# A change to a kernel

A Trainium2 kernel in raw Bass. Each change is traced through the code before it is run; then its result is given, and at the end why.

## The inputs

From the reference program:

~~~python
D_MODEL = 1024
BATCH = 1
SEQ = 1024
DEPTH = 1
BRANCH_WIDTH = D_MODEL // 2
N_BRANCHES = 4
CHUNK = 64
CONV_WIDTH = 4
NORM_EPS = 1e-6
HGRN_HEADS = 4
HGRN_EXPAND = BRANCH_WIDTH // HGRN_HEADS
HGRN_FDIM = HGRN_HEADS * HGRN_EXPAND
HGRN_VDIM = BRANCH_WIDTH
HGRN_VHEAD = HGRN_VDIM // HGRN_HEADS
SSD_DINNER = BRANCH_WIDTH
SSD_HEADDIM = 64
SSD_HEADS = SSD_DINNER // SSD_HEADDIM
SSD_GROUPS = 2
SSD_HPG = SSD_HEADS // SSD_GROUPS
SSD_STATE = 64
SSD_CONV_DIM = SSD_DINNER + 2 * SSD_GROUPS * SSD_STATE
GLA_HEADS = 4
GLA_KDIM = BRANCH_WIDTH // 2
GLA_VDIM = BRANCH_WIDTH
GLA_HEAD_K = GLA_KDIM // GLA_HEADS
GLA_HEAD_V = GLA_VDIM // GLA_HEADS
GLA_GATE_RANK = 16
GLA_GATE_NORMALIZER = 16.0
LRU_WIDTH = BRANCH_WIDTH
LRU_BLOCKS = 8
LRU_BLOCK = LRU_WIDTH // LRU_BLOCKS
LRU_C = 8.0
D_FF = ((8 * D_MODEL // 3 + 255) // 256) * 256
D_IN = sum(IN_SPLITS)
F32 = jnp.float32
_first_inputs = first_inputs
_narrow_inputs = first_inputs
DEPTH_2 = 2
D_HEAD = 64
GRID_W = 64
def setup_inputs(seed=0):
    out = dict(first_inputs(seed))
    for name, value in second_inputs(seed + 1).items():
        if name != "x":
            out[name + "_2"] = value
    return out
def setup_inputs(seed=0):
    import zlib
    import numpy as np
    out = dict(_drawn_inputs(seed))
    spreads = {}
    factors = {'gla_gate_b': 3.336,
     'lru_ba': 8.0,
     'lru_bx': 5.877,
     'norm_e_2': 3.571,
     'gq_a_2': 8.0,
     'gk_a_2': 8.0,
     'rpb_a_2': 4.7,
     'gq_b_2': 8.0,
     'gk_b_2': 8.0,
     'g_cq_2': 8.0,
     'g_ckv_2': 7.996,
     'gq_c_2': 8.0,
     'gk_c_2': 8.0,
     'gq_d_2': 21.64,
     'lam_q1_2': 16.159,
     'lam_k1_2': 34.712,
     'lam_k2_2': 42.564,
     'gk_d_2': 8.0,
     'g_sub_d_2': 8.0}
    for name, (base, spread) in spreads.items():
        noise = np.random.default_rng([zlib.crc32(name.encode()), seed]).standard_normal(out[name].shape)
        drawn = base * np.exp(spread * noise) if base else spread * noise
        out[name] = __import__('jax').numpy.asarray(drawn.astype(out[name].dtype))
    for name, factor in factors.items():
        out[name] = (out[name] * factor).astype(out[name].dtype)
    return out
~~~

## The kernel

This version passes the check below. Parts that the changes do not touch are left out, as marked.

~~~python
from contextlib import ExitStack
import math
import numpy as np
# ... lines 4 to 9 stand in the diff
AX = mybir.AxisListType
P = 128
D = 1024
L = 1024
KD = D // P
NT = L // P
EPS = 1e-6
HQ, HF, HI, HG = 0, 512, 1024, 1536
SZ, SX, SDT = 2048, 2560, 3328
GQ, GK, GV, GG, GLR = 3336, 3592, 3848, 4360, 4872
LX, LG, MG = 4888, 5400, 5912
DFF = 2816
NF = DFF // P
EQA, EKA, EVA, EQB, EKB, EVB, EG = 0, 512, 1024, 1536, 2048, 2176, 2304
OCQ, OCKV, OKPE, OQD, OKD, OVD, OG = 0, 256, 384, 416, 928, 1440, 1952
# ... lines 25 to 37 left out
NPAR = _at
# ... lines 39 to 44 left out
def build(nc, a):
# ... lines 46 to 55 stand in the diff
        SM = sb("SM", [P, 40])
        PS = [ctx.enter_context(nc.psum_tensor(f"ps{i}", [P, L], F32)) for i in range(4)]
        def sem(name):
            return ctx.enter_context(nc.semaphore(name))
        s_cst_in = sem("cst_in")
        s_dve_step = sem("dve_step")
        s_act_step = sem("act_step")
# ... lines 63 to 68 stand in the diff
        s_dt_done = sem("dt_done")
# ... lines 70 to 90 left out
        s_bd_zero = sem("bd_zero")
        s_bd_in = sem("bd_in")
# ... lines 93 to 95 left out
        s_lsp_in = sem("lsp_in")
# ... lines 97 to 99 left out
        s_tab_in = sem("tab_in")
# ... lines 101 to 113 left out
        filled = [ctx.enter_context(nc.semaphore(f"filled{i}")) for i in range(4)]
        freed = [ctx.enter_context(nc.semaphore(f"freed{i}")) for i in range(4)]
        w_in = [ctx.enter_context(nc.semaphore(f"w_in{i}")) for i in range(4)]
        def A(i):
            return AR[:, i, :]
        def par(name, j=0, p=P):
            c = PC[name] + j
            return PAR[0:p, c:c + 1]
# ... lines 122 to 125 left out
        MSKF = MSK[:, :, :].rearrange("p a b -> p (a b)").bitcast(F32)
        epsc = CST[:, CEPS:CEPS + 1]
        def tt(ap):
# ... lines 129 to 140 stand in the diff
            for _ in main:
                next(side, None)
            for _ in side:
# ... lines 144 to 153 left out
        win, wbr, wout, wfi, wfo = a["w_in"][0], a["w_branch"][0], a["w_out"][0], a["w_ffn_in"][0], a["w_ffn_out"][0]
        wie, woe, wio, woo = a["w_in_e_2"][0], a["w_out_e_2"][0], a["w_in_o_2"][0], a["w_out_o_2"][0]
        wcq, wckv = a["w_cq_b_2"][0], a["w_ckv_b_2"][0]
        def cols(w, c0, m=P, k0=0, nk=8):
            return w[k0 * P:(k0 + nk) * P, c0:c0 + m].rearrange("(k p) c -> p k c", p=P)
        @block.tensor
        def _(pe):
            def opn(name):
                n = njobs[0]
                njobs[0] += 1
                assert name not in J, name
                J[name] = n
                return PS[n % 4], n
# ... lines 167 to 186 stand in the diff
                pe.wait_ge(freed[n % 4], n // 4)
                for t in range(NT):
                    mm = pe.transpose(pt[:, t * P:t * P + P], src[:, t * P:t * P + P], IDENT)
                mm.then_inc(filled[n % 4], 1)
            def reduce_job(name, mat, srcs, m=P):
                pt, n = opn(name)
                pe.wait_ge(freed[n % 4], n // 4)
                for h in range(2):
                    for i, s in enumerate(srcs):
                        mm = pe.matmul(pt[0:m, h * 512:h * 512 + 512], mat, s[0:m, h * 512:h * 512 + 512],
                                       start=i == 0, stop=i == len(srcs) - 1)
                mm.then_inc(filled[n % 4], 1)
# ... lines 199 to 206 stand in the diff
                if n >= 4:
                    pe.wait_ge(freed[n % 4], n // 4)
                for t in range(NT):
                    mm = pe.transpose(pt[:, t * P:t * P + P], AR[:, t, f * P:f * P + P], IDENT)
# ... lines 211 to 220 stand in the diff
                    pe.wait_ge(s_dt_done, 1)
                    pt, n = opn(("dtt",))
                    pe.wait_ge(freed[n % 4], n // 4)
                    for i, src in enumerate((A(0), A(2))):
# ... lines 225 to 291 left out
                    reduce_job(("yn", f // 2), cm("o256"), [A(12), A(14)])
# ... lines 293 to 315 stand in the diff
                pe.wait_ge(freed[bank(("q", u))], turn(("q", u)))
# ... lines 317 to 345 left out
                for hh in range(nh):
# ... lines 347 to 355 left out
                    mm.then_inc(filled[n % 4], 1)
# ... lines 357 to 364 stand in the diff
                    pt, n = opn((nm, f))
                    pe.wait_ge(freed[n % 4], n // 4)
                    for h in range(2):
                        mm = pe.matmul(pt[:, h * 512:h * 512 + 512], A(20)[:, (i * 4 + f) * P:(i * 4 + f) * P + P],
# ... lines 369 to 375 stand in the diff
                assert nj % 4 == 0 and nwt % 4 == 0
                J[name] = n0
                body = []
# ... lines 379 to 413 stand in the diff
                run(name, 2, [([(lambda i, j=j, k0=k0: (w, j * P, i, 4, k0), nk) for k0, nk in chunks], rhs)
# ... lines 415 to 422 stand in the diff
            proj("ffn_out", wfo, lambda k: A(k), [(0, 8), (8, 8), (16, 6)], hidden)
            norm(2)
            def headnorm(i, name, mat, src, m=P):
                reduce_job(("hn", i), mat, [src], m)
# ... lines 427 to 435 left out
            def hn(name, mat, m=P):
                pe.wait_ge(freed[bank(name)], turn(name))
# ... lines 438 to 483 stand in the diff
                gemm(("qc", h), cols(wcq, h * 96, 96, nk=2), rhs=lambda k: A(18 + k), m=96, nk=2)
# ... lines 485 to 491 stand in the diff
                yield
# ... lines 493 to 498 left out
                if h % 2 == 0:
                    p = h // 2
                    src = wckv.rearrange("k (h c) -> k h c", c=128)[:, 2 * p:2 * p + 2, 64:128]
                    gemm(("vc", p), src, rhs=lambda k: A(28), nk=1)
                yield
                if h % 2 == 0:
                    pe.wait_ge(freed[bank(("vc", p))], turn(("vc", p)))
                    transposes(("vct", p), A(27))
# ... lines 507 to 528 stand in the diff
                nu = len(units)
                base = cnt["unit"]
                nm = 2 if kind == "D" else 1
                for s in range(nu + LAG + 1 + (3 if kind == "D" else 0)):
# ... lines 533 to 651 left out
        def _(sp):
            sp.dma_start(CST[:, :], a["cst"]).then_inc(s_cst_in, 16)
            sp.dma_start(PAR[:, :], a["par"]).then_inc(s_cst_in, 16)
# ... lines 655 to 658 left out
            def load(w, src, m, kp, nk, dup):
                dst = WR[:, w % 4]
                if len(src.shape) == 2:
                    dst = dst[0:kp, 0, 0:m]
                elif src.shape[1] == 2 and src.shape[2] == 64:
                    dst = dst[:, 0, :].rearrange("p (h c) -> p h c", h=2)
                elif dup:
                    dst = dst.rearrange("p k (two c) -> p k two c", two=2)[:, 0:nk, 0, :]
                    sp.dma_start(dst, src).then_inc(w_dup, 16)
                    dst = WR[:, w % 4].rearrange("p k (two c) -> p k two c", two=2)[:, 0:nk, 1, :]
                    sp.wait_ge(w_dup, 16 * (dups[0] + 1))
                    dups[0] += 1
                else:
                    dst = dst[:, 0:nk, 0:m]
                sp.dma_start(dst, src).then_inc(w_in[w % 4], 16)
# ... lines 674 to 680 stand in the diff
                    def issue(i, kk, prev):
                        src, _, nk = body[kk]
                        wm, c0, ii, step, k0 = src(i)
# ... lines 684 to 690 left out
                        sp.dma_start(WR[:, (w + kk) % 4, 0:nk, :], ap).then_inc(w_in[(w + kk) % 4], 16)
# ... lines 692 to 703 left out
                else:
                    src, n, m, kp, nk, dup = e
# ... lines 706 to 712 left out
        def _(act):
            done = {}
# ... lines 715 to 730 stand in the diff
                    act.wait_ge(freed[n % 4], n // 4 + 1)
# ... lines 732 to 741 left out
            act.activation(SM[0:8, 0:1], par("alog", 0, 8), ACT.Exp).then_inc(s_nega, 1)
# ... lines 743 to 752 left out
            for k in range(6):
# ... lines 754 to 760 stand in the diff
                act.wait_ge(freed[bank(("sx", k))], turn(("sx", k)))
# ... lines 762 to 809 left out
            for u in range(6):
# ... lines 811 to 875 left out
                for hh in range(nh):
# ... lines 877 to 880 left out
                    act.activation(A(24), t[:, :], ACT.Copy).then_inc(s_act_step, 1)
# ... lines 882 to 891 left out
# ... lines 892 to 898 stand in the diff
                act.activation(A(16), PS[bank(("lx", k))][:, :], ACT.Copy)\
                    .then_inc(freed[bank(("lx", k))], 1)
                act.wait_ge(freed[bank(("lx", k))], turn(("lx", k)))
                act.wait_ge(filled[bank(("lg", k))], turn(("lg", k)))
                act.activation(A(23), PS[bank(("lg", k))][:, :], ACT.Gelu_apprx_tanh)\
                    .then_inc(freed[bank(("lg", k))], 1)
                act.wait_ge(freed[bank(("lg", k))], turn(("lg", k)))
# ... lines 906 to 921 left out
            n0 = J["merge"]
# ... lines 923 to 931 left out
# ... lines 932 to 940 stand in the diff
# ... lines 941 to 944 left out
# ... lines 945 to 956 stand in the diff
# ... lines 957 to 959 left out
                act.activation(dst[0:m, :], t[0:m, :], ACT.Copy).then_inc(s_act_step, 1)
# ... lines 961 to 971 left out
            def to_sbuf(name):
                act.wait_ge(filled[bank(name)], turn(name))
                act.activation(A(27), PS[bank(name)][:, :], ACT.Copy).then_inc(freed[bank(name)], 1)
                act.wait_ge(freed[bank(name)], turn(name))
            def to_tokens(name, dst):
                act.wait_ge(filled[bank(name)], turn(name))
                act.activation(dst, PS[bank(name)][:, :], ACT.Copy).then_inc(freed[bank(name)], 1)
# ... lines 979 to 1029 left out
            def prep_c0():
                tables(1)
                act.wait_ge(s_hn_done, cnt["hn"])
                for j in range(2):
                    act.wait_ge(filled[bank(("cq", j))], turn(("cq", j)))
                    t = PS[bank(("cq", j))]
                    act.activation(A(18 + j), t[:, :], ACT.Copy).then_inc(s_act_step, 1)
                    act.wait_ge(s_act_step, tick(s_act_step))
                    act.activation(A(22 + 2 * j), t[:, :], ACT.Square)\
                        .then_inc(freed[bank(("cq", j))], 1)
                    act.wait_ge(freed[bank(("cq", j))], turn(("cq", j)))
                root()
# ... lines 1042 to 1048 stand in the diff
            def prep_c(h):
# ... lines 1050 to 1062 left out
                act.activation(kt[0:64, :], t[0:64, :], ACT.Copy).then_inc(s_act_step, 1)
# ... lines 1064 to 1067 left out
                act.activation(kt[64:96, :], MSKF[64:96, :], ACT.Copy).then_inc(s_act_step, 1)
                act.wait_ge(s_act_step, tick(s_act_step))
                act.activation(A(22)[64:96, :], MSKF[64:96, :], ACT.Square).then_inc(s_kraw, 1)
# ... lines 1071 to 1164 left out
            weave(att_a(), chain(8, prep_a(1), prep_a(2), prep_a(3)))
# ... lines 1166 to 1173 stand in the diff
            act.wait_ge(freed[bank(("lam",))], turn(("lam",)))
            weave(prep_c0(), ())
            weave(prep_c(0), ())
# ... lines 1177 to 1182 stand in the diff
                    .then_inc(freed[bank(("out", t))], 1)
# ... lines 1184 to 1187 left out
        def _(v):
            done = {}
            def tick(sem):
                done[sem.name] = done.get(sem.name, 0) + 1
                return done[sem.name]
            def TT(o, x, y, op):
                return v.tensor_tensor(o, x, y, op)
# ... lines 1195 to 1198 left out
            def STT(o, x, s, y, op0, op1):
                return v.scalar_tensor_tensor(out=o, in0=x, scalar=s, in1=y, op0=op0, op1=op1)
            def add_square(i, k):
# ... lines 1202 to 1213 stand in the diff
                if then is not None:
                    add_square(then, KD - 1)
# ... lines 1216 to 1221 stand in the diff
                    if k >= 2:
                        add_square(i, k - 1)
                add_square(i, KD - 1)
            def conv(src, dst, w, nf, fi, b):
                TS(dst, src, par(w, 3 * nf + fi), par(b, fi), ALU.mult, ALU.add).then_inc(s_dve_step, 1)
                v.wait_ge(s_dve_step, tick(s_dve_step))
                for s in (1, 2, 3):
                    STT(dst[:, s:L], src[:, 0:L - s], par(w, (3 - s) * nf + fi), dst[:, s:L], ALU.mult, ALU.add).then_inc((s_conv if s == 3 else s_dve_step), 1)
# ... lines 1230 to 1236 stand in the diff
            for k in range(6):
                v.wait_ge(freed[bank(("sx", k))], turn(("sx", k)))
                conv(A(25 + k % 2), A(8 + k), "scw", 6, k, "scb")
            v.wait_ge(s_dt_ln, 1)
            STT(A(0)[0:8, :], A(0)[0:8, :], 0.0, A(1)[0:8, :], ALU.max, ALU.add).then_inc(s_dve_step, 1)
# ... lines 1242 to 1253 left out
            TT(T27[:, 256:320], T27[:, 192:256], T27[:, 128:192], ALU.subtract).then_inc(s_dve_step, 1)
# ... lines 1255 to 1338 left out
            for u in range(6):
# ... lines 1340 to 1410 left out
                for hh in range(nh):
# ... lines 1412 to 1416 left out
                    dst = A(u) if u < 4 else A(8 + 2 * (u - 4) + hh)
# ... lines 1418 to 1448 left out
            for k in range(4):
# ... lines 1450 to 1458 left out
                TT(A(19), A(19), A(17), ALU.mult).then_inc(s_dve_step, 1)
                v.wait_ge(s_dve_step, tick(s_dve_step))
                v.wait_ge(s_lru_q, 3 * k + 3)
                TT(A(21), A(21), A(19), ALU.mult).then_inc(s_dve_step, 1)
                v.wait_ge(s_dve_step, tick(s_dve_step))
                v.tensor_tensor_scan(A(22), A(18), A(21), 0.0, ALU.mult, ALU.add).then_inc(s_dve_step, 1)
                v.wait_ge(s_dve_step, tick(s_dve_step))
                TT(A(12 + k), A(22), A(23), ALU.mult).then_inc(s_ys, 1)
                v.wait_ge(s_ys, tick(s_ys))
            n0 = J["merge"]
            with v.Fori(0, KD) as i:
                dst = AR[:, bass.ds(i + 16, 1), :]
                for b in range(4):
# ... lines 1472 to 1475 left out
                    v.tensor_tensor(dst if b == 0 else o, A(24 + b % 2), PS[nb % 4][:, :], ALU.mult)\
                        .then_inc(freed[nb % 4], 1)
                    v.wait_ge(freed[nb % 4], i * 2 + (nb // 4 + 1))
# ... lines 1479 to 1497 stand in the diff
                    ng, nu = n1 + 2 * j, n1 + 2 * j + 1
                    v.wait_ge(freed[ng % 4], i + (ng // 4 + 1))
                    v.wait_ge(filled[nu % 4], i + (nu // 4 + 1))
# ... lines 1501 to 1508 stand in the diff
            TT(SM[0:64, 31:32], PAR[0:64, PC["lq2"]:PC["lq2"] + 1], PAR[0:64, PC["lk2"]:PC["lk2"] + 1], ALU.mult).then_inc(s_lam_e, 1)
            v.wait_ge(s_lam_e, tick(s_lam_e))
            def hn(x, g, m=P):
# ... lines 1512 to 1515 left out
                STT(x[0:m, :], x[0:m, :], g[0:m], A(23)[0:m, :], ALU.mult, ALU.mult).then_inc(s_hn_done, 1)
# ... lines 1517 to 1603 left out
            def attend(kind, nu, scale, odst, gate, nv, o0):
                base = cnt["unit"]
                nm = 2 if kind == "D" else 1
                for s in range(nu + LAG + 1 + (3 if kind == "D" else 0)):
# ... lines 1608 to 1673 left out
                    if s < nu:
# ... lines 1675 to 1682 left out
                        n2 = 2 if kind in "AD" else 1
# ... lines 1684 to 1713 left out
            def att_d():
                steps = attend("D", 32, 0.125, lambda u: A(4 + u // 8), None, P, lambda u: 0)
                for s, _ in enumerate(steps):
                    yield
                    if s >= 8 and s % 8 == POST:
# ... lines 1719 to 1722 left out
                        STT(A(4 + h), A(4 + h), SM[:, 28:29], A(23), ALU.mult, ALU.mult).then_inc(s_dve_step, 1)
                        v.wait_ge(s_dve_step, tick(s_dve_step))
                        v.wait_ge(freed[bank(("gd", h))], turn(("gd", h)))
                        TT(A(4 + h), A(4 + h), A(14 + h % 2), ALU.mult).then_inc(s_od_done, 1)
# ... lines 1727 to 1731 left out
            weave(prep_bkv(), ())
# ... lines 1733 to 1739 stand in the diff
            TS(SM[:, 29:30], SM[:, 29:30], -LAM_INIT, None, ALU.add).then_inc(s_dve_step, 1)
            v.wait_ge(s_dve_step, tick(s_dve_step))
            TS(SM[:, 28:29], par("gsub"), 1.0 - LAM_INIT).then_inc(s_dve_step, 1)
            v.wait_ge(s_dve_step, tick(s_dve_step))
            weave(prep_c0(), ())
            weave(prep_c(0), ())
# ... lines 1746 to 1761 stand in the diff
    cst = np.zeros((P, NCST), np.float32)
# ... lines 1763 to 1806 left out
    part = angles(t, 16, 500000.0)
    table(2, "pD", [(b, 8, part) for b in (0, 64)])
    return cst, msk.reshape(P, -1), rope
def pack(x):
    par = np.zeros((P, NPAR), np.float32)
# ... lines 1812 to 1847 left out
    return par
def kernel(**inputs):
# ... lines 1850 to 1856 stand in the diff
        arrays[f"in_{name}"] = arr
        a[name] = nc.dram_tensor(f"in_{name}", arr.shape, mybir.dt.from_np(arr.dtype), kind="ExternalInput").ap()
    for n in ("x", "w_in", "w_branch", "w_out", "w_ffn_in", "w_ffn_out", "w_in_e_2", "w_out_e_2", "w_in_o_2",
              "w_out_o_2", "w_cq_b_2", "w_ckv_b_2", "gla_gate_w", "lru_wa", "lru_wx"):
# ... lines 1861 to 1865 left out
    give("par", pack(inputs))
# ... lines 1867 to 1872 stand in the diff
    return res.results[0]["out"]
~~~

## The check

Each version is built for the chip and then run in the instruction-level simulator with its race detector on. The run must end, and the outputs must be finite and agree with the reference within bounds. A version can fail by a data race, a semaphore race, a deadlock, NaN or inf, wrong values, a read of memory that it has not written, or a refusal by the build. The simulator fills memory that was never written with NaN and refuses most reads of bytes that still belong to an earlier tile.

## Change 1, to the kernel above

~~~diff
--- before.py
+++ after.py
@@ -4,6 +4,7 @@
 import concourse.bass as bass
 from concourse import mybir
 F32 = mybir.dt.float32
+F32R = mybir.dt.float32r
 I32 = mybir.dt.int32
 ALU = mybir.AluOpType
 ACT = mybir.ActivationFunctionType
@@ -46,10 +47,17 @@
     with ExitStack() as ctx:
         def sb(name, shape, dt=F32):
             return ctx.enter_context(nc.sbuf_tensor(name, shape, dt))
+        def room():
+            return (nc.sbuf_base + 31) // 32 * 32
+        h_at = room()
         H = sb("H", [P, KD, L])
-        XN = sb("XN", [P, KD, L])
+        XH = sb("XH", [P, KD, L], F32R)
+        XL = nc.alloc_sbuf_tensor_at("XL", [P, KD, L], F32R, offset=h_at)
         AR = sb("AR", [P, 29, L])
+        w_at = room()
         WR = sb("WR", [P, 4, 8, P])
+        WH = sb("WH", [P, 4, 8, P], F32R)
+        WL = nc.alloc_sbuf_tensor_at("WL", [P, 4, 8, P], F32R, offset=w_at)
         CST = sb("CST", [P, NCST])
         MSK = sb("MSK", [P, NLEV + 1, P], I32)
         PAR = sb("PAR", [P, NPAR])
@@ -63,6 +71,12 @@
         s_nsq = sem("nsq")
         s_sumsq = sem("sumsq")
         s_normed = sem("normed")
+        s_xhi = sem("xhi")
+        s_xsplit = sem("xsplit")
+        s_whi = sem("whi")
+        s_wsplit = sem("wsplit")
+        s_spilled = sem("spilled")
+        h_in = [sem(f"h_in{k}") for k in range(KD)]
         s_conv = sem("conv")
         s_ssd_silu = sem("ssd_silu")
         s_dt_ln = sem("dt_ln")
@@ -129,12 +143,16 @@
             return ap.rearrange("p (t i) -> p t i", i=P)
         J = {}
         njobs = [0]
-        WL = []
+        loads = []
+        splits = []
         nw = [0]
+        nsplit = [0]
         def bank(name):
             return J[name] % 4
         def turn(name):
             return J[name] // 4 + 1
+        def norm_turn(i):
+            return i - (i > 2)
         block = ctx.enter_context(nc.Block())
         def weave(main, side):
             main, side = iter(main), iter(side)
@@ -167,20 +185,35 @@
             def weight(src, n, m=P, kp=P, nk=8, dup=False):
                 w = nw[0]
                 nw[0] += 1
-                WL.append((src, n, m, kp, nk, dup))
-                pe.wait_ge(w_in[w % 4], 16 * (w // 4 + 1))
-                return WR[:, w % 4]
-            def gemm(name, src, rhs=None, m=P, kp=P, nk=8, dup=False, first=None, o0=0):
-                rhs = rhs or (lambda k: XN[:, k, :])
+                loads.append((src, n, m, kp, nk, dup))
+                return w
+            def gemm(name, src, rhs, m=P, kp=P, nk=8, dup=False):
                 pt, n = opn(name)
                 pe.wait_ge(freed[n % 4], n // 4)
-                wt = weight(src, n, m, kp, nk, dup)
+                w = weight(src, n, m, kp, nk, dup)
+                pe.wait_ge(w_in[w % 4], 16 * (w // 4 + 1))
                 for h in range(2):
                     for k in range(nk):
-                        if first and h == 0:
-                            first(k)
-                        mm = pe.matmul(pt[o0:o0 + m, h * 512:h * 512 + 512], wt[0:kp, k, 0:m],
+                        mm = pe.matmul(pt[0:m, h * 512:h * 512 + 512], WR[0:kp, w % 4, k, 0:m],
                                        rhs(k)[0:kp, h * 512:h * 512 + 512], start=k == 0, stop=k == nk - 1)
+                mm.then_inc(filled[n % 4], 1)
+            def xgemm(name, src, m=P, dup=False, norm=None):
+                pt, n = opn(name)
+                pe.wait_ge(freed[n % 4], n // 4)
+                w = weight(src, n, m, P, 8, dup)
+                splits.append(("weight", w, m))
+                nsplit[0] += 1
+                pe.wait_ge(s_wsplit, nsplit[0])
+                if norm is not None:
+                    splits.append(("norm", norm))
+                for h in range(2):
+                    for k in range(KD):
+                        if norm is not None and h == 0:
+                            pe.wait_ge(s_xsplit, norm_turn(norm) * KD + k + 1)
+                        for i, (wp, xp) in enumerate(((WH, XH), (WL, XH), (WH, XL))):
+                            mm = pe.matmul(pt[0:m, h * 512:h * 512 + 512], wp[:, w % 4, k, 0:m],
+                                           xp[:, k, h * 512:h * 512 + 512], start=k == 0 and i == 0,
+                                           stop=k == KD - 1 and i == 2)
                 mm.then_inc(filled[n % 4], 1)
             def transposes(name, src, p=P, m=P):
                 pt, n = opn(name)
@@ -199,8 +232,6 @@
             def norm(i):
                 pe.wait_ge(s_sumsq, (i + 1) * (KD - 1))
                 reduce_job(("norm", i), cm("o1024"), [A(28)])
-            def normed(i):
-                return lambda k: pe.wait_ge(s_normed, i * KD + k + 1)
             pe.wait_ge(s_cst_in, 16 * 11)
             for f in range(KD):
                 pt, n = opn(("x", f))
@@ -211,10 +242,10 @@
                 mm.then_inc(filled[n % 4], 1)
             norm(0)
             for f in range(4):
-                gemm(("z", f), cols(win, SZ + f * P), first=normed(0) if f == 0 else None)
+                xgemm(("z", f), cols(win, SZ + f * P), norm=0 if f == 0 else None)
             for f in range(6):
-                gemm(("sx", f), cols(win, SX + f * P))
-            gemm(("dt",), cols(win, SDT, 8), m=8)
+                xgemm(("sx", f), cols(win, SX + f * P))
+            xgemm(("dt",), cols(win, SDT, 8), m=8)
             for f in range(4):
                 pe.wait_ge(s_ssd_silu, f + 1)
                 if f == 0:
@@ -293,23 +324,23 @@
             for u in range(6):
                 nh = 1 if u < 4 else 2
                 if u < 4:
-                    gemm(("q", u), cols(win, HQ + u * P))
-                    gemm(("k", u), cols(win, HF + u * P))
+                    xgemm(("q", u), cols(win, HQ + u * P))
+                    xgemm(("k", u), cols(win, HF + u * P))
                     vc, gc = [HI + u * P], [HG + u * P]
                 else:
                     w = u - 4
                     if w == 0:
-                        gemm(("glr",), cols(win, GLR, 16), m=16)
-                    gemm(("q", u), cols(win, GQ + w * P))
-                    gemm(("k", u), cols(win, GK + w * P))
+                        xgemm(("glr",), cols(win, GLR, 16), m=16)
+                    xgemm(("q", u), cols(win, GQ + w * P))
+                    xgemm(("k", u), cols(win, GK + w * P))
                     pe.wait_ge(freed[bank(("glr",))], turn(("glr",)))
                     gemm(("gz", u), a["gla_gate_w"][0][:, w * P:w * P + P], rhs=lambda k: A(11), kp=16, nk=1)
                     vc = [GV + (2 * w + hh) * P for hh in range(2)]
                     gc = [GG + (2 * w + hh) * P for hh in range(2)]
                 for hh in range(nh):
-                    gemm(("g", u, hh), cols(win, gc[hh]))
+                    xgemm(("g", u, hh), cols(win, gc[hh]))
                 for hh in range(nh):
-                    gemm(("v", u, hh), cols(win, vc[hh]))
+                    xgemm(("v", u, hh), cols(win, vc[hh]))
                     pe.wait_ge(freed[bank(("v", u, hh))], turn(("v", u, hh)))
                     transposes(("vt", u, hh), A(24))
                 dk = P // nh
@@ -357,8 +388,8 @@
                     pe.wait_ge(freed[bank(("o", u, hh))], turn(("o", u, hh)))
                     reduce_job(("on", u, hh), cm("o128"), [A(21)])
             for f in range(4):
-                gemm(("lx", f), cols(win, LX + f * P))
-                gemm(("lg", f), cols(win, LG + f * P))
+                xgemm(("lx", f), cols(win, LX + f * P))
+                xgemm(("lg", f), cols(win, LG + f * P))
                 pe.wait_ge(s_conv, 6 + f + 1)
                 pe.wait_ge(s_bd_in, 64)
                 for i, nm in enumerate(("lr", "li")):
@@ -369,7 +400,7 @@
                                        A(17)[:, h * 512:h * 512 + 512], start=True, stop=True)
                     mm.then_inc(filled[n % 4], 1)
             pe.wait_ge(s_ys, 16)
-            def run(name, iters, jobs, first=None):
+            def run(name, iters, jobs, first=None, norm=None):
                 n0, w0 = njobs[0], nw[0]
                 nj = len(jobs)
                 nwt = sum(len(ws) for ws, _ in jobs)
@@ -379,35 +410,55 @@
                 for k, (ws, _) in enumerate(jobs):
                     for src, nk in ws:
                         body.append((src, n0 + k, nk))
-                WL.append(("run", iters, nj, body))
+                loads.append(("run", iters, nj, body))
+                if norm is not None:
+                    splits.append(("norm", norm))
+                ns0 = nsplit[0]
+                per = sum(rhs is None for _, rhs in jobs)
+                if per:
+                    splits.extend(("weight", w0 + i * nwt + at, P) for i in range(iters)
+                                  for at, (_, rhs) in enumerate(jobs) if rhs is None)
+                nsplit[0] += per * iters
                 njobs[0] += nj * iters
                 nw[0] += nwt * iters
                 with pe.Fori(0, iters) as i:
-                    w = w0
+                    w, ns = w0, ns0
                     for k, (ws, rhs) in enumerate(jobs):
                         n = n0 + k
                         pe.wait_ge(freed[n % 4], i * (nj // 4) + n // 4)
                         pt = PS[n % 4]
+                        if rhs is None:
+                            ns += 1
+                            pe.wait_ge(s_wsplit, i * per + ns)
+                            for h in range(2):
+                                for c in range(KD):
+                                    if norm is not None and k == 0 and h == 0:
+                                        pe.wait_ge(s_xsplit, norm_turn(norm) * KD + c + 1)
+                                    for part, (wp, xp) in enumerate(((WH, XH), (WL, XH), (WH, XL))):
+                                        mm = pe.matmul(pt[:, h * 512:h * 512 + 512], wp[:, w % 4, c, :],
+                                                       xp[:, c, h * 512:h * 512 + 512], start=c == 0 and part == 0,
+                                                       stop=c == KD - 1 and part == 2)
+                            w += 1
+                            mm.then_inc(filled[n % 4], 1)
+                            continue
                         tot = sum(nk for _, nk in ws)
                         at = 0
                         for src, nk in ws:
                             pe.wait_ge(w_in[w % 4], i * (nwt // 4 * 16) + 16 * (w // 4 + 1))
-                            wt = WR[:, w % 4]
                             for h in range(2):
                                 for kk in range(nk):
                                     c = at + kk
                                     if first and k == 0 and h == 0:
                                         first(c)
-                                    mm = pe.matmul(pt[:, h * 512:h * 512 + 512], wt[:, kk, :],
+                                    mm = pe.matmul(pt[:, h * 512:h * 512 + 512], WR[:, w % 4, kk, :],
                                                    rhs(c)[:, h * 512:h * 512 + 512],
                                                    start=c == 0, stop=c == tot - 1)
                             at += nk
                             w += 1
                         mm.then_inc(filled[n % 4], 1)
-            xn = lambda k: XN[:, k, :]
             jobs = []
             for b in range(4):
-                jobs.append(([(lambda i, b=b: (win, MG + b * D, i, 1, 0), 8)], xn))
+                jobs.append(([(lambda i, b=b: (win, MG + b * D, i, 1, 0), 8)], None))
                 jobs.append(([(lambda i, b=b: (wbr[b], 0, i, 1, 0), 4)], lambda k, b=b: A(4 * b + k)))
             run("merge", KD, jobs)
             def proj(name, w, rhs, chunks, first):
@@ -415,8 +466,8 @@
                               for j in range(4)], first)
             proj("wout", wout, lambda k: A(16 + k), [(0, 8)], lambda k: pe.wait_ge(s_merge_add, 3 * (k + 1)))
             norm(1)
-            run("ffn_in", NF // 2, [([(lambda i, j=j, s=s: (wfi, s * DFF + j * P, i, 2, 0), 8)], xn)
-                                    for j in range(2) for s in range(2)], normed(1))
+            run("ffn_in", NF // 2, [([(lambda i, j=j, s=s: (wfi, s * DFF + j * P, i, 2, 0), 8)], None)
+                                    for j in range(2) for s in range(2)], norm=1)
             def hidden(k):
                 n = J["ffn_in"] + 2 * k + 1
                 pe.wait_ge(freed[n % 4], n // 4 + 1)
@@ -438,46 +489,46 @@
                 reduce_job(("hn", cnt["hn"]), mat, [A(22)], m)
                 cnt["hn"] += 1
             def prep_a(p):
-                gemm(("qa", p), cols(wie, EQA + p * P), first=normed(3) if p == 0 else None)
+                xgemm(("qa", p), cols(wie, EQA + p * P), norm=3 if p == 0 else None)
                 yield
                 hn(("qa", p), cm("blk64"))
-                gemm(("ka", p), cols(wie, EKA + p * P))
+                xgemm(("ka", p), cols(wie, EKA + p * P))
                 yield
                 hn(("ka", p), cm("blk64"))
-                gemm(("va", p), cols(wie, EVA + p * P))
+                xgemm(("va", p), cols(wie, EVA + p * P))
                 yield
                 pe.wait_ge(freed[bank(("va", p))], turn(("va", p)))
                 transposes(("vat", p), A(27))
                 yield
-                gemm(("ga", p), cols(wie, EG + p * P))
+                xgemm(("ga", p), cols(wie, EG + p * P))
                 yield
             def prep_bkv():
                 for j in range(2):
-                    gemm(("kb", j), cols(wie, EKB + j * 64, 64), dup=True)
+                    xgemm(("kb", j), cols(wie, EKB + j * 64, 64), dup=True)
                     hn(("kb", j), cm("blk64"))
                     rope(cnt["hn"] - 1, cm("pB"), A(10 + j))
-                gemm(("vb",), cols(wie, EVB))
+                xgemm(("vb",), cols(wie, EVB))
                 pe.wait_ge(freed[bank(("vb",))], turn(("vb",)))
                 transposes(("vbt",), A(27))
                 yield
             def prep_b(p):
-                gemm(("qb", p), cols(wie, EQB + p * P))
+                xgemm(("qb", p), cols(wie, EQB + p * P))
                 yield
                 hn(("qb", p), cm("blk64"))
-                gemm(("gb", p), cols(wie, EG + 512 + p * P))
+                xgemm(("gb", p), cols(wie, EG + 512 + p * P))
                 yield
                 rope(cnt["hn"] - 1, cm("pB"), A(8 + p % 2))
                 yield
             def prep_c0():
-                gemm(("cq", 0), cols(wio, OCQ), first=normed(4))
-                gemm(("cq", 1), cols(wio, OCQ + P))
+                xgemm(("cq", 0), cols(wio, OCQ), norm=4)
+                xgemm(("cq", 1), cols(wio, OCQ + P))
                 pe.wait_ge(freed[bank(("cq", 0))], turn(("cq", 0)))
                 pe.wait_ge(freed[bank(("cq", 1))], turn(("cq", 1)))
                 reduce_job(("hn", cnt["hn"]), cm("o256"), [A(22), A(24)])
                 cnt["hn"] += 1
-                gemm(("ckv",), cols(wio, OCKV))
+                xgemm(("ckv",), cols(wio, OCKV))
                 hn(("ckv",), cm("o128"))
-                gemm(("kpe",), cols(wio, OKPE, 32), m=32, o0=64)
+                xgemm(("kpe",), cols(wio, OKPE, 32), m=32)
                 pe.wait_ge(s_hn_done, cnt["hn"])
                 yield
             def prep_c(h):
@@ -485,7 +536,7 @@
                 yield
                 hn(("qc", h), cm("o96", 96, 96), 96)
                 if h % 2 == 0:
-                    gemm(("gc", h // 2), cols(wio, OG + h // 2 * P))
+                    xgemm(("gc", h // 2), cols(wio, OG + h // 2 * P))
                 yield
                 rope(cnt["hn"] - 1, cm("pC", 96, 96), A(8 + h % 2), 96)
                 gemm(("kc", h), cols(wckv, h * 128, 64, nk=1), rhs=lambda k: A(28), m=64, nk=1)
@@ -507,22 +558,22 @@
                 yield
                 yield
             def prep_d(h):
-                gemm(("qd", h), cols(wio, OQD + h * P))
+                xgemm(("qd", h), cols(wio, OQD + h * P))
                 yield
                 hn(("qd", h), cm("blk64"))
-                gemm(("kd", h), cols(wio, OKD + h * P))
+                xgemm(("kd", h), cols(wio, OKD + h * P))
                 yield
                 rope(cnt["hn"] - 1, cm("pD"), A(8 + h % 2))
                 yield
                 hn(("kd", h), cm("blk64"))
                 yield
                 rope(cnt["hn"] - 1, cm("pD"), A(10 + h % 2))
-                gemm(("vd", h), cols(wio, OVD + h * P))
+                xgemm(("vd", h), cols(wio, OVD + h * P))
                 yield
                 pe.wait_ge(freed[bank(("vd", h))], turn(("vd", h)))
                 transposes(("vdt", h), A(27))
                 yield
-                gemm(("gd", h), cols(wio, OG + 512 + h * P))
+                xgemm(("gd", h), cols(wio, OG + 512 + h * P))
                 yield
                 yield
             def attend(kind, units, q, k, v, dk, ready, o0, dv):
@@ -674,7 +725,7 @@
             dups = [0]
             w_dup = s_pre_f
             w = 0
-            for e in WL:
+            for e in loads:
                 if e[0] == "run":
                     _, iters, nj, body = e
                     nb = len(body)
@@ -715,16 +766,29 @@
             def tick(sem):
                 done[sem.name] = done.get(sem.name, 0) + 1
                 return done[sem.name]
+            reloads = [1]
             def square(i, k):
                 if k >= 3:
                     act.wait_ge(s_sumsq, i * (KD - 1) + k - 2)
                 act.activation(A(26 + k % 2) if k else A(28), H[:, k, :], ACT.Square).then_inc(s_nsq, 1)
                 act.wait_ge(s_nsq, tick(s_nsq))
+                if i != 2:
+                    act.dma_start(a["spill"][k], H[:, k, :]).then_inc(s_spilled, 16)
             def rms(i):
                 act.wait_ge(filled[bank(("norm", i))], turn(("norm", i)))
                 act.activation(A(25), PS[bank(("norm", i))][:, :], ACT.Sqrt, bias=epsc)\
                     .then_inc(freed[bank(("norm", i))], 1)
                 act.wait_ge(freed[bank(("norm", i))], turn(("norm", i)))
+                if i != 2:
+                    for k in range(KD):
+                        act.wait_ge(s_normed, i * KD + k + 1)
+                        act.activation(XH[:, k, :], A(26 + k % 3), ACT.Copy).then_inc(s_xhi, 1)
+                        act.wait_ge(s_xhi, tick(s_xhi))
+            def reload():
+                act.wait_ge(s_spilled, 16 * KD * reloads[0])
+                for k in range(KD):
+                    act.dma_start(H[:, k, :], a["spill"][k]).then_inc(h_in[k], 16)
+                reloads[0] += 1
             def norm_after(name, i):
                 for k in range(KD):
                     n = J[name] + k
@@ -754,7 +818,7 @@
                 if k >= 2:
                     act.wait_ge(s_conv, k - 1)
                 if k == 0:
-                    act.wait_ge(s_normed, KD)
+                    act.wait_ge(s_xsplit, KD)
                 act.wait_ge(filled[bank(("sx", k))], turn(("sx", k)))
                 act.activation(A(25 + k % 2), PS[bank(("sx", k))][:, :], ACT.Copy)\
                     .then_inc(freed[bank(("sx", k))], 1)
@@ -892,7 +956,12 @@
             act.wait_ge(s_act_step, tick(s_act_step))
             act.activation(SM[:, 4:8], SM[:, 4:8], ACT.Exp, scale=-1.0).then_inc(s_lsp_in, 1)
             act.wait_ge(s_lsp_in, tick(s_lsp_in))
-            act.wait_ge(s_lsp_in, 1)
+            act.wait_ge(s_bd_zero, 1)
+            bd = A(20).rearrange("p (i f c) -> p i f c", i=2, c=P)
+            for i, w in enumerate((a["lru_wa"][0], a["lru_wx"][0])):
+                wv = w.rearrange("(f two) d e -> two d f e", two=2)
+                for j in range(2):
+                    act.dma_start(bd[j * 64:j * 64 + 64, i, :, j * 64:j * 64 + 64], wv[j]).then_inc(s_bd_in, 16)
             for k in range(4):
                 act.wait_ge(s_ys, 12 + k)
                 act.wait_ge(filled[bank(("lx", k))], turn(("lx", k)))
@@ -932,9 +1001,12 @@
             merge(0)
             with act.Fori(1, KD) as i:
                 merge(i)
+            n = n0 + 8 * KD - 2
+            act.wait_ge(filled[n % 4], n // 4 + 1)
+            reload()
             norm_after("wout", 1)
             n1 = J["ffn_in"]
-            act.wait_ge(s_normed, 2 * KD)
+            act.wait_ge(s_xsplit, 2 * KD)
             def ffn(i):
                 for j in range(2):
                     ng, nu = n1 + 2 * j, n1 + 2 * j + 1
@@ -945,12 +1017,15 @@
             ffn(0)
             with act.Fori(1, NF // 2) as i:
                 ffn(i)
+            n = n1 + 2 * NF - 1
+            act.wait_ge(filled[n % 4], n // 4 + 1)
+            reload()
             norm_after("ffn_out", 2)
             for k in range(KD):
                 act.wait_ge(s_normed, 2 * KD + k + 1)
                 square(3, k)
             rms(3)
-            act.wait_ge(s_normed, 4 * KD)
+            act.wait_ge(s_xsplit, 3 * KD)
             cnt = {"hn": 0, "unit": 0, "s": 0, "vs": 0}
             def raw(name, dst, sq, m=P):
                 if cnt["hn"]:
@@ -1042,7 +1117,7 @@
                 raw(("ckv",), A(28), A(22))
                 root()
                 act.wait_ge(filled[bank(("kpe",))], turn(("kpe",)))
-                act.activation(MSKF[64:96, :], PS[bank(("kpe",))][64:96, :], ACT.Copy)\
+                act.activation(MSKF[64:96, :], PS[bank(("kpe",))][0:32, :], ACT.Copy)\
                     .then_inc(freed[bank(("kpe",))], 1)
                 act.wait_ge(freed[bank(("kpe",))], turn(("kpe",)))
                 yield
@@ -1166,8 +1241,10 @@
             weave(prep_bkv(), ())
             weave(prep_b(0), ())
             weave(att_b(), chain(16, prep_b(1), prep_b(2), prep_b(3)))
+            act.wait_ge(filled[bank(("gb", 3))], turn(("gb", 3)))
+            reload()
             norm_after("wout_e", 4)
-            act.wait_ge(s_normed, 5 * KD)
+            act.wait_ge(s_xsplit, 4 * KD)
             act.wait_ge(filled[bank(("lam",))], turn(("lam",)))
             act.activation(SM[:, 32:34], PS[bank(("lam",))][:, 0:2], ACT.Exp)\
                 .then_inc(freed[bank(("lam",))], 1)
@@ -1177,6 +1254,8 @@
             weave(att_c(), chain(8, *[prep_c(h) for h in range(1, 8)]))
             weave(prep_d(0), ())
             weave(att_d(), chain(8, *[prep_d(h) for h in range(1, 4)]))
+            act.wait_ge(filled[bank(("gd", 3))], turn(("gd", 3)))
+            reload()
             for t in range(NT):
                 act.wait_ge(filled[bank(("out", t))], turn(("out", t)))
                 act.activation(A(16 + t), PS[bank(("out", t))][:, :], ACT.Copy)\
@@ -1202,12 +1281,15 @@
                 v.wait_ge(s_nsq, i * KD + k + 1)
                 TT(A(28), A(28), A(26 + k % 2), ALU.add).then_inc(s_sumsq, 1)
                 v.wait_ge(s_sumsq, tick(s_sumsq))
-            def norm(i, w, dst, then=None):
+            def norm(i, w, then=None):
                 v.wait_ge(freed[bank(("norm", i))], turn(("norm", i)))
                 v.reciprocal(A(25), A(25)).then_inc(s_dve_step, 1)
                 v.wait_ge(s_dve_step, tick(s_dve_step))
                 for k in range(KD):
-                    STT(dst[:, k, :], H[:, k, :], par(w, k), A(25), ALU.mult, ALU.mult).then_inc(s_normed, 1)
+                    if then is None and k >= 3:
+                        v.wait_ge(s_xsplit, norm_turn(i) * KD + k - 2)
+                    dst = H[:, k, :] if then is not None else A(26 + k % 3)
+                    STT(dst, H[:, k, :], par(w, k), A(25), ALU.mult, ALU.mult).then_inc(s_normed, 1)
                     v.wait_ge(s_normed, tick(s_normed))
                     if then is not None and k >= 2:
                         add_square(then, k - 1)
@@ -1216,6 +1298,7 @@
             def residual_norm(name, i):
                 for k in range(KD):
                     n = J[name] + k
+                    v.wait_ge(h_in[k], 16 * ["wout", "ffn_out", "wout_e"].index(name) + 16)
                     v.wait_ge(filled[n % 4], n // 4 + 1)
                     TT(H[:, k, :], H[:, k, :], PS[n % 4][:, :], ALU.add).then_inc(freed[n % 4], 1)
                     v.wait_ge(freed[n % 4], n // 4 + 1)
@@ -1230,7 +1313,7 @@
                     v.wait_ge((s_conv if s == 3 else s_dve_step), tick((s_conv if s == 3 else s_dve_step)))
             for k in range(1, KD):
                 add_square(0, k)
-            norm(0, "nmix", XN)
+            norm(0, "nmix")
             v.wait_ge(s_nega, 1)
             TS(SM[0:8, 1:2], SM[0:8, 0:1], -1.0).then_inc(s_dve_step, 1)
             v.wait_ge(s_dve_step, tick(s_dve_step))
@@ -1479,19 +1562,8 @@
                     if b:
                         v.tensor_tensor(dst, dst, o, ALU.add).then_inc(s_merge_add, 1)
                         v.wait_ge(s_merge_add, i * 3 + b)
-            def residual(name):
-                n2 = J[name]
-                with v.Fori(0, 2) as i:
-                    for j in range(4):
-                        n = n2 + j
-                        v.wait_ge(filled[n % 4], i + (n // 4 + 1))
-                        h = H[:, bass.ds(i * 4 + j, 1), :]
-                        v.tensor_tensor(h, h, PS[n % 4][:, :], ALU.add).then_inc(freed[n % 4], 1)
-                for j in range(4):
-                    n = n2 + 4 + j
-                    v.wait_ge(freed[n % 4], n // 4 + 1)
             residual_norm("wout", 1)
-            norm(1, "nffn", XN)
+            norm(1, "nffn")
             n1 = J["ffn_in"]
             with v.Fori(0, NF // 2) as i:
                 for j in range(2):
@@ -1501,8 +1573,8 @@
                     v.tensor_tensor(AR[:, bass.ds(i * 2 + j, 1), :], A(24 + j), PS[nu % 4][:, :], ALU.mult)\
                         .then_inc(freed[nu % 4], 1)
             residual_norm("ffn_out", 2)
-            norm(2, "nf", H, then=3)
-            norm(3, "ne", XN)
+            norm(2, "nf", then=3)
+            norm(3, "ne")
             cnt = {"hn": 0, "unit": 0, "rope": 0}
             TT(SM[0:64, 30:31], PAR[0:64, PC["lq1"]:PC["lq1"] + 1], PAR[0:64, PC["lk1"]:PC["lk1"] + 1], ALU.mult).then_inc(s_dve_step, 1)
             v.wait_ge(s_dve_step, tick(s_dve_step))
@@ -1733,7 +1805,7 @@
             weave(prep_b(0), ())
             weave(att_b(), chain(16, prep_b(1), prep_b(2), prep_b(3)))
             residual_norm("wout_e", 4)
-            norm(4, "no", XN)
+            norm(4, "no")
             v.wait_ge(freed[bank(("lam",))], turn(("lam",)))
             TT(SM[:, 29:30], SM[:, 33:34], SM[:, 32:33], ALU.subtract).then_inc(s_dve_step, 1)
             v.wait_ge(s_dve_step, tick(s_dve_step))
@@ -1746,16 +1818,36 @@
             weave(att_c(), chain(8, *[prep_c(h) for h in range(1, 8)]))
             weave(prep_d(0), ())
             weave(att_d(), chain(8, *[prep_d(h) for h in range(1, 4)]))
-            residual("wout_o")
+            for k in range(KD):
+                n = J["wout_o"] + k
+                v.wait_ge(h_in[k], 16 * 4)
+                v.wait_ge(filled[n % 4], n // 4 + 1)
+                TT(H[:, k, :], H[:, k, :], PS[n % 4][:, :], ALU.add).then_inc(freed[n % 4], 1)
+                v.wait_ge(freed[n % 4], n // 4 + 1)
         @block.gpsimd
         def _(pool):
-            pool.wait_ge(s_bd_zero, 1)
-            bd = A(20).rearrange("p (i f c) -> p i f c", i=2, c=P)
-            for i, w in enumerate((a["lru_wa"][0], a["lru_wx"][0])):
-                wv = w.rearrange("(f two) d e -> two d f e", two=2)
-                for j in range(2):
-                    pool.dma_start(bd[j * 64:j * 64 + 64, i, :, j * 64:j * 64 + 64], wv[j]).then_inc(s_bd_in, 16)
-            pool.wait_ge(s_bd_in, 64)
+            done = {}
+            def tick(sem):
+                done[sem.name] = done.get(sem.name, 0) + 1
+                return done[sem.name]
+            for e in splits:
+                if e[0] == "weight":
+                    _, w, m = e
+                    hi, lo, full = WH[:, w % 4, :, 0:m], WL[:, w % 4, :, 0:m], WR[:, w % 4, :, 0:m]
+                    pool.wait_ge(w_in[w % 4], 16 * (w // 4 + 1))
+                    pool.tensor_copy(hi, full).then_inc(s_whi, 1)
+                    pool.wait_ge(s_whi, tick(s_whi))
+                    pool.tensor_tensor(lo, full, hi, ALU.subtract).then_inc(s_wsplit, 1)
+                    pool.wait_ge(s_wsplit, tick(s_wsplit))
+                elif e[0] == "norm":
+                    i = e[1]
+                    t = norm_turn(i)
+                    pool.wait_ge(s_spilled, 16 * KD * (t + 1))
+                    for k in range(KD):
+                        pool.wait_ge(s_xhi, t * KD + k + 1)
+                        pool.tensor_tensor(XL[:, k, :], A(26 + k % 3), XH[:, k, :], ALU.subtract)\
+                            .then_inc(s_xsplit, 1)
+                        pool.wait_ge(s_xsplit, tick(s_xsplit))
 def rotation(ang):
     return np.cos(ang).astype(np.float32), np.sin(ang).astype(np.float32)
 def constants():
@@ -1850,7 +1942,8 @@
     import numpy as _np
     import concourse.bacc as _bacc
     from concourse.bass_utils import run_bass_kernel_spmd as _run
-    nc = _bacc.Bacc("TRN2", target_bir_lowering=False, num_devices=1)
+    nc = _bacc.Bacc("TRN2", target_bir_lowering=False, num_devices=1,
+                     dynamic_dma_scratch_size=512)
     arrays, a = {}, {}
     def give(name, arr):
         arr = _np.ascontiguousarray(arr)
@@ -1867,6 +1960,7 @@
     r = _np.pad(_np.asarray(inputs["rpb_a_2"])[0], ((0, 0), (0, 0), (48, 48)))
     r = _np.lib.stride_tricks.sliding_window_view(r, 64, axis=2)[:, :, ::-1, :].transpose(0, 2, 1, 3)
     give("rpb", _np.ascontiguousarray(r).reshape(4, 128, 960))
+    a["spill"] = nc.dram_tensor("spill", (KD, P, L), F32, kind="Internal").ap()
     a["out"] = nc.dram_tensor("out", (1, L, D), F32, kind="ExternalOutput").ap()
     build(nc, a)
     res = _run(nc, [arrays], core_ids=[0])
~~~

### Trace

1. Hunks in order.
- F32R is added.
- XH replaces XN. XL is placed at `h_at`, over H. WH is new. WL is placed at `w_at`, over WR.
- There are six new scalar semaphores and `h_in[8]`. The python list WL becomes `loads`, joined by `splits`, `nsplit` and `norm_turn`.
- `gemm` loses `first` and `o0`. `xgemm` issues three F32R products per k.
- `run` handles `rhs is None`. The projections move to xgemm.
- kpe moves to PSUM partitions 0-31.
- ACT gains spills, XH copies, `reload` and the bd DMAs.
- DVE norm writes A(26+k%3). The residuals wait on `h_in`.
- Pool loses its DMAs and walks `splits`.
- DMA scratch becomes 512, and DRAM `spill` is added.

2. Space. The large tensors are H 32768, XH 32768, AR 29*4096 = 118784, WR 16384 and WH 16384, in all 217088 bytes. About 11,600 of the 229376 bytes remain for CST, MSK, PAR and SM after the 512 of scratch and these tensors. Earlier, with 16 KiB of scratch, about 212,800 were usable and the tensors took 200704, so about 12,100 remained. SM takes 160. NCST, NLEV and NPAR are in omitted lines, so the total cannot be formed. The margin shrank by 512 bytes, which leaves a small open risk.

3. Is a 512-byte scratch legal with DMAs in flight? The scratch serves SWDGE descriptors. The printed Pool block has no `dma_start` left, and its four moved to ACT, which is HWDGE. No cast occurs in them, nor in the F32 spill and reload.

4. Weight slots. For ("z",0), w=0, Pool waits `w_in[0]` at 16, copies WR to WH, waits `s_whi` 1, then writes `lo = full - hi` on WR's own bytes, element over element. PE waits `s_wsplit` 1. Can the load of w=4 overtake the split? The SP waits are omitted, but `loads` still carries job n for reuse after `filled`. That matmul follows `s_wsplit`, so the split has finished. The WH write for w=4 follows `w_in[0]` at 32, hence also the old reader. A slot used by plain `gemm` in between only adds older, in-order PE reads.

5. Widths. dt has m=8 and glr m=16, and Pool splits `0:m` only, matching PE's `0:m`. For kb, m defaults to 128 with dup. The first half lands before the second through `w_dup`, and only the second raises w_in. All 128 columns are written before Pool reads them.

6. Loop counts. In merge, nwt=8 and per=4, with None jobs at 0,2,4,6. `splits` lists w0+8i+{0,2,4,6}. PE waits `i*4+ns0+1..4`: trip 0 needs ns0+1..4, trip 7 needs ns0+29..32. The total is 32, matching `nsplit[0] += per * iters`. For ffn_in, per=4 over 11 trips gives 44. The WR jobs of merge keep their `w_in` wait.

7. Norm pipeline, norm 0. DVE writes A(26+k%3) for k=0,1,2. ACT waits s_normed k+1 and writes XH[k]. Pool waits s_xhi k+1 and writes XL[k]. At k=3 DVE rewrites A(26) after `s_xsplit` 1, at k=7 A(27) after 5; that is the count of item k-3. A(28) also holds the square sum: PE read it before `filled`, ACT's Sqrt followed, and DVE waited on freed, so it is free.

8. Does XL[k] destroy live H? H[k] has been read by DVE before s_normed k+1, and by the squares before the norm job. The spill reads are held by `s_spilled, 16*KD*(t+1)`, the full sum of all eight DMAs. No later spill can be issued until the norm completes, so partial completions of another DMA cannot fill the count. H[k+1] lies at other bytes.

9. Turn numbers. `norm_turn` gives 0,1,2,3 for i=0,1,3,4. Thresholds for xsplit are 8,16,24,32, matching ACT's `KD`, `2*KD`, `3*KD`, `4*KD`. `rms` uses `i*KD+k+1` on s_normed, which does count norm 2. Spills skip i=2, giving 128,256,384,512. `reload` waits 128*reloads for 1..4, equal.

10. Reload over XL.
- Merge: the last x job is n0+56+6 = n0+62 = `n0 + 8 * KD - 2`.
- ffn_in: 44 jobs, the last n1+43 = `n1 + 2 * NF - 1`.
- Then gb3 and gd3, each the last xgemm of its chain.

ACT waits their `filled`, so PE has finished XL and XH. DVE waits h_in 16,32,48 and finally `16 * 4`, one DMA per semaphore per round.

11. Is DRAM `spill` reused safely? Reload 1 reads spill[k] and raises h_in[k]. DVE adds and raises freed, and ACT squares H[k] after that result before spilling again. The next write follows the old read's completion. For i=3 the spilled H is norm 2's output, waited by `2 * KD + k + 1`. Norm 2 writes H in place, elementwise.

12. Can Pool's order deadlock? z0's list is weight, then norm, and PE waits s_wsplit, then s_xsplit. In ffn_in the norm stands before the weights. At that norm Pool needs ACT's spills and copies, which need DVE, which needs Pool's own earlier counts. No later split is required. cq0's weight load needs only earlier PE jobs, and the reloads precede DVE's residuals, so there is no cycle.

13. A(26) to A(28) afterwards. The sx copies write A(25) and A(26) only after `s_xsplit` KD. ffn, prep_a and prep_c0 have the equal gates of step 9. DVE's later writes there depend on those ACT results.

14. bd DMAs. ACT waits `s_bd_zero` before the lx loop, and PE still waits `s_bd_in` 64. The increment of s_bd_zero is in an omitted line. If it depended on ACT work after this point it would hang, but nothing printed shows that.

15. kpe. PE writes partitions 0-31, and ACT reads `[0:32]` into 64-95. Both starts are multiples of 32 with 32 partitions, and the consumers of MSKF are unchanged.

16. Operand rules. XH, XL, WH and WL are all written through F32R handles, by ACT or Pool, SBUF only. PSUM output stays fp32, 512 columns in one bank. Each group has one start and one stop. hi*hi + lo*hi + hi*lo drops only lo*lo, so accuracy stays near fp32. The Trainium skill does not say how a Pool op rounds to float32r; the residual subtraction tolerates any rounding of hi.

17. The removed `residual` waited freed for the last four jobs. The new loop waits freed for all eight with identical totals, so PE's final waits still match.

18. Weighing. No printed line fails. The riskiest access is Pool's XL[k] over H[k], closed by `s_spilled, 16*KD*(t+1)` with `s_xhi`. What remains is the SBUF remainder and builder acceptance of the float32r forms. The forecast is a pass.

Verdict before the run: it passes the check (chance of passing: 80 in 100).

### Result

The version passed the check.

## Why change 1 passed

A near version failed with a data race:

~~~text
RaceCondition: Single-core race (core 0)
WRITE(AR) without proper synchronization with prior op READ(AR) which is Pool instruction #340, but this WRITE is only synchronized with Pool instructions through #338. The current op is SDMA packets on HWDGE queue of Activation (qActDynamicHW) engines 0,1,2,3,4,5,6,7,8,9,10,11,12,13,14,15 (#75 on engine 0).
Prior Instruction I-23518 :  PL TensorTensor wait:S[xhi]>=31 out=[dt.float32r@XL_49_set+6144:[[8192, 128], [1, 1024]]] in=[dt.float32@AR_set+26624:[[29696, 128], [1, 1024]], dt.float32r@XH_set+6144:[[8192, 128], [1, 1024]]] op=AluOpType.subtract  update:S[xsplit]++1
[cut]
~~~

From that version to this one:

~~~diff
--- before.py
+++ after.py
@@ -819,5 +819,5 @@
                     act.wait_ge(s_conv, k - 1)
                 if k == 0:
-                    act.wait_ge(s_normed, KD)
+                    act.wait_ge(s_xsplit, KD)
                 act.wait_ge(filled[bank(("sx", k))], turn(("sx", k)))
                 act.activation(A(25 + k % 2), PS[bank(("sx", k))][:, :], ACT.Copy)\
@@ -1007,5 +1007,5 @@
             norm_after("wout", 1)
             n1 = J["ffn_in"]
-            act.wait_ge(s_normed, 2 * KD)
+            act.wait_ge(s_xsplit, 2 * KD)
             def ffn(i):
                 for j in range(2):
@@ -1026,5 +1026,5 @@
                 square(3, k)
             rms(3)
-            act.wait_ge(s_normed, 4 * KD)
+            act.wait_ge(s_xsplit, 3 * KD)
             cnt = {"hn": 0, "unit": 0, "s": 0, "vs": 0}
             def raw(name, dst, sq, m=P):
@@ -1245,5 +1245,5 @@
             reload()
             norm_after("wout_e", 4)
-            act.wait_ge(s_normed, 5 * KD)
+            act.wait_ge(s_xsplit, 4 * KD)
             act.wait_ge(filled[bank(("lam",))], turn(("lam",)))
             act.activation(SM[:, 32:34], PS[bank(("lam",))][:, 0:2], ACT.Exp)\
~~~

The weak point is `A(26 + k % 3)`. These AR slots carry each normed row from DVE through ACT to Pool's subtraction into XL, and ACT reuses them soon afterwards. `s_normed` counts only DVE's writes, whereas `s_xsplit` counts Pool's finished reads.

The near version's message fits norm 4. `S[xhi]>=31` is `t * KD + k + 1` with t=3 and k=6, and the AR offset 26624 is 26*1024, which is `A(26)`. There ACT had waited only for `act.wait_ge(s_normed, 5 * KD)`. DVE's last STT, k=7, had waited for `s_xsplit` 3*8+7-2 = 29, the Pool read of k=4. That matches "only synchronized with Pool instructions through #338": #340 is k=6, so #338 is k=4, and k=5 to 7 stay unordered.

The writer is a DMA on ACT's HWDGE queue into AR, likely issued by `tables(1)` in `prep_c0`, whose body is left out. It comes before ACT's first wait for a cq job, so PE's own `s_xsplit` waits did not cover it.

`act.wait_ge(s_xsplit, 4 * KD)` waits for 32, all of Pool's reads, before that DMA is issued. The deciding rule comes from the message and the code: storage may be rewritten only once the writer is ordered after its last reader's completion, which here the producer's count `s_normed` does not supply.

On a chip. No chip run of this version is shown, and a pass in the simulator leaves that open.

The trace in hindsight. The forecast was right. Step 13 decided it: the gates on A(26) to A(28) wait for `s_xsplit`, with prep_c0 named. It did not name the ACT DMA into AR or show that PE's waits miss it, and step 18 ranked XL over H as the riskiest access instead.

Step 1 is false: "six new scalar semaphores"; there are five (xhi, xsplit, whi, wsplit, spilled) besides `h_in[8]`.

The pass settles for the build and simulator the open doubts of steps 2, 14 and 16: space, `s_bd_zero` and the float32r forms. Steps 4, 12 and 14, the last sentence of step 13 and PE's final waits in step 17 rested in part on left-out lines.

To carry over. When a change adds a later reader on another engine to a rotating scratch slot, check that every subsequent writer of that slot, DMAs included, is ordered after that reader's completion, by a wait for its count or through a chain of waits that includes it, and not only after the producer's. A reuse throttle such as `k - 2` leaves the last three reads uncovered.
